# A change to a kernel

A Trainium2 kernel in Tile for eight cores. Each change is traced through the code before it is run; then its result is given, and at the end why.

## The inputs

From the reference program:

~~~python
D_MODEL = 1024
BATCH = 1
SEQ = 512
DEPTH = 1
EPS = 1e-6
N_SUB = 3
D_FF = 2816
CHUNK = 64
HG_HEADS = 4
HG_DK = 128
HG_DV = 128
HG_QK = HG_HEADS * HG_DK
HG_WIDTH = HG_HEADS * HG_DV
GLA_HEADS = 4
GLA_DK = 64
GLA_DV = 128
GLA_K = GLA_HEADS * GLA_DK
GLA_V = GLA_HEADS * GLA_DV
GLA_RANK = 16
GLA_NORMALIZER = 16.0
IN_SPLITS = (HG_QK, HG_QK, HG_WIDTH, HG_WIDTH,
             GLA_K, GLA_K, GLA_V, GLA_V, GLA_RANK,
             D_MODEL, D_MODEL)
IN_WIDTH = sum(IN_SPLITS)
IN_OFFSETS = tuple(int(o) for o in np.cumsum(IN_SPLITS)[:-1])
kernel_name = 'hybrid_hgrn2_gla_macaron_adaln'
_drawn_inputs = setup_float32
def setup_float32(seed: int = 0) -> dict:
    key = jax.random.key(0)
    ks = jax.random.split(key, 20)
    D = D_MODEL
    def w(k, shape, fan_in, s=1.0):
        return jax.random.normal(k, shape, jnp.float32) * (s * fan_in ** -0.5)
    return {
        'x': jax.random.normal(ks[0], (BATCH, SEQ, D), jnp.float32),
        'c': jax.random.normal(ks[1], (BATCH, D), jnp.float32),
        'w_ada': w(ks[2], (DEPTH, D, N_SUB * 3 * D), D, 0.5),
        'b_ada': 0.02 * jax.random.normal(ks[3], (DEPTH, N_SUB * 3 * D), jnp.float32),
        'norm_gains': 1.0 + 0.02 * jax.random.normal(ks[4], (DEPTH, N_SUB, D), jnp.float32),
        'ffn1_w_in': w(ks[5], (DEPTH, D, 2 * D_FF), D),
        'ffn1_w_down': w(ks[6], (DEPTH, D_FF, D), D_FF),
        'w_in_mix': w(ks[7], (DEPTH, D, IN_WIDTH), D),
        'w_gk_up': w(ks[8], (DEPTH, GLA_RANK, GLA_K), GLA_RANK),
        'b_gk_up': 0.1 * jax.random.normal(ks[9], (DEPTH, GLA_K), jnp.float32),
        'lb_logits': 0.5 * jax.random.normal(ks[10], (DEPTH + 1, HG_QK), jnp.float32),
        'hg_norm': 1.0 + 0.02 * jax.random.normal(ks[11], (DEPTH, HG_DV), jnp.float32),
        'gla_norm': 1.0 + 0.02 * jax.random.normal(ks[12], (DEPTH, GLA_DV), jnp.float32),
        'w_up_hg': w(ks[13], (DEPTH, HG_WIDTH, D), HG_WIDTH),
        'w_up_gla': w(ks[14], (DEPTH, GLA_V, D), GLA_V),
        'w_out': w(ks[15], (DEPTH, D, D), D),
        'ffn2_w_in': w(ks[16], (DEPTH, D, 2 * D_FF), D),
        'ffn2_w_down': w(ks[17], (DEPTH, D_FF, D), D_FF),
        'final_norm': 1.0 + 0.02 * jax.random.normal(ks[18], (D,), jnp.float32),
    }
def setup_float32(seed=0):
    import zlib
    import numpy as np
    out = dict(_drawn_inputs(seed))
    spreads = {}
    factors = {'b_ada': 3.137,
     'norm_gains': 8.0,
     'b_gk_up': 8.0,
     'lb_logits': 8.0,
     'hg_norm': 8.0,
     'gla_norm': 8.0,
     'final_norm': 2.906}
    for name, (base, spread) in spreads.items():
        noise = np.random.default_rng([zlib.crc32(name.encode()), seed]).standard_normal(out[name].shape)
        drawn = base * np.exp(spread * noise) if base else spread * noise
        out[name] = __import__('jax').numpy.asarray(drawn.astype(out[name].dtype))
    for name, factor in factors.items():
        out[name] = (out[name] * factor).astype(out[name].dtype)
    return out
def setup_inputs():
    return {k: jnp.asarray(v).astype(jnp.bfloat16) for k, v in setup_float32(0).items()}
~~~

## The kernel

This version passes the check below. Parts that the changes do not touch are left out, as marked.

~~~python
import numpy as np
import ml_dtypes
from concourse import bass, mybir
BF = mybir.dt.bfloat16
F32 = mybir.dt.float32
I32 = mybir.dt.int32
ACT = mybir.ActivationFunctionType
OP = mybir.AluOpType
NC = 8
EPS = 1e-6
LEVELS = (64, 32, 16, 8, 4, 2, 1, 128)
def input_shard_spec():
# ... lines 13 to 33 left out
def _level_masks():
    m = np.zeros((128, 8, 2, 64), np.float32)
    s = np.arange(128)
    for i, l in enumerate(LEVELS[:7]):
# ... lines 38 to 43 left out
def _decay_sums():
    m = np.zeros((128, 10, 128), np.float32)
    s = np.arange(128)
    for i, l in enumerate(LEVELS[:7]):
# ... lines 48 to 55 left out
def kernel(tc, ins, outs):
    nc = tc.nc
    out = outs[0]
    G = [list(range(NC))]
    H = 2
    T = 512 // H
    W = T // NC
    class Ordered:
        def __init__(self, eng):
            self._eng = eng
        def __getattr__(self, name):
            f = getattr(self._eng, name)
            def call(*a, **k):
                r = f(*a, **k)
                return tc.keep_in_program_order(r) if hasattr(r, "ins") else r
            return call
    V, S, PE, GP = Ordered(nc.vector), Ordered(nc.scalar), Ordered(nc.tensor), Ordered(nc.gpsimd)
    SP = Ordered(nc.sync)
    pid = nc.partition_id()
    hi = pid >> 2
    j4 = pid & 3
    core_tab = nc.inline_tensor(_core_table(), name="core_tab")
    mask_tab = nc.inline_tensor(_level_masks().astype(ml_dtypes.bfloat16), name="mask_tab")
    sum_tab = nc.inline_tensor(_decay_sums().astype(ml_dtypes.bfloat16), name="sum_tab")
    eye_tab = nc.inline_tensor(np.eye(128, dtype=np.float32).astype(ml_dtypes.bfloat16), name="eye_tab")
    import contextlib
    with contextlib.ExitStack() as es:
        cp = es.enter_context(tc.sbuf_pool(name="const", bufs=1))
        wk = es.enter_context(tc.sbuf_pool(name="work", bufs=2))
        wp = es.enter_context(tc.sbuf_pool(name="wp", bufs=1))
        at = es.enter_context(tc.sbuf_pool(name="attn", bufs=1))
        pp = es.enter_context(tc.psum_pool(name="ps", bufs=8))
        def ptile(shape, dt=F32):
            return pp.tile(shape, dt, name="bank", tag="bank")
        m0_all = cp.tile([128, 8, 16], F32, name="m0_all")
        mg_all = cp.tile([128, 8, 8], F32, name="mg_all")
        m1_all = cp.tile([128, 8, 16], F32, name="m1_all")
        m2_all = cp.tile([128, 8, 32], F32, name="m2_all")
        hall = [[cp.tile([128, 8, 8, W], BF, name=f"hall{s}_{h}") for h in range(H)] for s in range(3)]
        red = [[[cp.tile([128, 8, 4, W], BF, name=f"red{s}_{h}_{q}") for q in range(2)] for h in range(H)] for s in range(3)]
        yall = [cp.tile([128, 8, T], BF, name=f"yall{h}") for h in range(H)]
        recvs = [m0_all, mg_all, m1_all, m2_all] + [t for r in hall for t in r] + [t for r in red for a in r for t in a] + yall
        ident = cp.tile([128, 128], BF, name="ident")
        vecA = cp.tile([96, 128], BF, name="vecA")
        vecB = cp.tile([16, 128], BF, name="vecB")
        cT = cp.tile([128, 1], BF, name="cT")
        xin = cp.tile([2 * W, 1024], BF, name="xin")
        ctab = cp.tile([128, 8], F32, name="ctab")
# ... lines 104 to 114 stand in the diff
        V.memset(vecB[:], 0.0)
        GP.dma_start(out=ctab[:], in_=core_tab[bass.ds(pid, 1), :, :].rearrange("o p c -> (o p) c"))
        chain = []
        def needs(d, e):
            tc.add_manual_dep(d.ins, e.ins.name, mybir.DependencyInfo(mybir.DependencyClass.Sync, mybir.DependencyReason.DATA), reason="pace")
        def wload(o, i, depth=2, after=None):
            d = SP.dma_start(out=o, in_=i)
            if after is not None:
                needs(d, after)
            if len(chain) >= depth:
                needs(d, chain[-depth])
            chain.append(d)
# ... lines 127 to 129 left out
        def load_ffn_in(name, w1, depth, pieces=((0, 0), (0, 1), (1, 0), (1, 1)), after=None):
            src = ins[name + "_w_in"][0].rearrange("(k p) n -> p k n", p=128)
            for gu, kk in pieces:
                wload(w1[:, 4 * kk:4 * kk + 4, gu, :], src[:, 4 * kk:4 * kk + 4, bass.ds(pid * 352 + gu * 2816, 352)], depth, after)
        def load_down(name, wd, depth=2):
            src = ins[name + "_w_down"][0]
# ... lines 136 to 141 left out
        mix = ins["w_in_mix"][0].rearrange("(k p) n -> p k n", p=128)
        wq = cp.tile([128, 8, 128], BF, name="wq")
        wf = cp.tile([128, 8, 128], BF, name="wf")
        wv = cp.tile([128, 8, 128], BF, name="wv")
        wg = cp.tile([128, 8, 128], BF, name="wg")
        wr = cp.tile([128, 8, 2, 128], BF, name="wr")
# ... lines 148 to 150 left out
        wout = cp.tile([128, 1024], BF, name="wout")
        def load_rest(after):
            SP.dma_start(out=vecB[0:8, :], in_=ins["final_norm"].rearrange("(k p) -> k p", p=128))
            SP.dma_start(out=vecB[8:10, :], in_=ins["lb_logits"][:, bass.ds(j4 * 128, 128)])
            SP.dma_start(out=vecB[10:11, 0:64], in_=ins["b_gk_up"][:, bass.ds(j4 * 64, 64)])
            SP.dma_start(out=vecB[11:12, :], in_=ins["hg_norm"][:, :])
            SP.dma_start(out=vecB[12:13, :], in_=ins["gla_norm"][:, :])
            SP.dma_start(out=wgku[:], in_=ins["w_gk_up"][0, :, bass.ds(j4 * 64, 64)])
            wload(wada[:, 2048:3072], ins["w_ada"][0, :, 2048:3072], 3, after)
            load_down("ffn1", w1dn, 3)
            wload(wada[:, 3072:5120], ins["w_ada"][0, :, 3072:5120], 3)
# ... lines 162 to 171 left out
            wload(wq[:, :, 0:64], mix[:, :, bass.ds(qo, 64)])
            wload(wq[:, :, 64:128], mix[:, :, bass.ds(q2, 64)])
            halves(wg, go)
            halves(wv, vo)
            wload(msum[:], sum_tab[:, :, :])
            for i in range(2):
                halves(wr[:, :, i, :], pid * 128 + 3600 + 1024 * i)
            for i in range(2):
                wload(wada[:, 5120 + 2048 * i:7168 + 2048 * i], ins["w_ada"][0, :, 5120 + 2048 * i:7168 + 2048 * i])
            wload(lmask[:], mask_tab[:, :, :, :].rearrange("p l g t -> p l (g t)"))
            wload(wup[:, 0:4, :], ins["w_up_hg"][0].rearrange("(h p) n -> p h n", p=128))
            wload(wup[:, 4:8, :], ins["w_up_gla"][0].rearrange("(h p) n -> p h n", p=128))
            wload(wout[:], ins["w_out"][0])
        def load_ffn2():
            w2in = ffn_in_tile("ffn2", wp, offset=0)
            w2dn = wp.tile([128, 3, 1024], BF, name="ffn2_dn", offset=11264)
            load_ffn_in("ffn2", w2in, 2)
            load_down("ffn2", w2dn)
            return w2in, w2dn
        ones_d = cp.tile([128, 128], BF, name="ones_d")
        ones_v = cp.tile([128, 128], BF, name="ones_v")
        epsc = cp.tile([128, 1], F32, name="epsc")
        onec = cp.tile([128, 1], F32, name="onec")
        GP.memset(ones_d[:], 1.0 / 1024)
        GP.memset(ones_v[:], 1.0 / 128)
        V.memset(epsc[:], EPS)
        V.memset(onec[:], 1.0)
        with tc.collective(replica_groups=G, shared_outs=[t[:] for t in recvs], sems=4 + 3 * H + 3 * H * 2 + 2 * H) as cc:
            semi = [0]
            def bcast(o, i, **kw):
                s = cc.sems[semi[0]]
# ... lines 203 to 217 stand in the diff
                    PE.matmul(ps[:], lhsT=ident[:], rhs=src, start=True, stop=True)
            vA = cp.tile([128, 96], F32, name="vA")
            vA8 = cp.tile([128, 72], F32, name="vA8")
            csil = cp.tile([128, 1], BF, name="csil")
            csg = cp.tile([128, 1], F32, name="csg")
            sigmoid(csg[:], cT[:], [128, 1], cp, "c")
            V.tensor_tensor(csil[:], csg[:], cT[:], OP.mult)
            tpA = ptile([128, 96], BF)
            PE.transpose(tpA[:], vecA[:], ident[0:96, 0:96])
            S.activation(vA8[:], tpA[:, 0:72], ACT.Copy, scale=0.125)
            V.tensor_copy(vA[:], tpA[:])
            modt = cp.tile([128, 72], F32, name="modt")
            gsc = cp.tile([128, 3, 8], F32, name="gsc")
            def cond(all_t, lo, n):
                mp = ptile([128, n])
                for j in range(n):
                    PE.matmul(mp[:, j:j + 1], lhsT=wada[:, 128 * (lo + j):128 * (lo + j) + 128], rhs=csil[:], start=True, stop=True)
                ms = cp.tile([128, n], F32, name=f"ms{lo}")
                done = V.tensor_tensor(ms[:], mp[:], vA8[:, lo:lo + n], OP.add)
                bcast(all_t[:], ms[:], repeat="R p j -> S p R j")
                return done
            def cond_sum(all_t, lo, n):
                V.tensor_reduce(out=modt[:, lo:lo + n], in_=all_t[:].rearrange("p r j -> p j r"), axis=mybir.AxisListType.X, op=OP.add)
            def make_gs(s):
                V.scalar_tensor_tensor(gsc[:, s, :], modt[:, 24 * s + 8:24 * s + 16], 1.0, vA[:, 72 + 8 * s:80 + 8 * s], op0=OP.add, op1=OP.mult)
            def half_gate(s):
                V.tensor_scalar(modt[:, 24 * s + 16:24 * s + 24], modt[:, 24 * s + 16:24 * s + 24], 0.5, None, OP.mult)
            load_ffn_in("ffn1", w1in, 2, ((0, 1), (1, 0)), cond(m0_all, 0, 16))
            xt = [cp.tile([128, 8, W], F32, name=f"xt{h}") for h in range(H)]
            tpx = ptile([128, 8, 2 * W], BF)
            for k in range(8):
                PE.transpose(tpx[:, k, :], xin[:, 128 * k:128 * k + 128], ident[0:2 * W, 0:2 * W])
# ... lines 250 to 252 left out
            def rstd_of(ms, n, tag):
                ln = wk.tile([128, n], F32, name="rs_ln" + tag)
                r = wk.tile([128, n], F32, name="rs_r" + tag)
                S.activation(ln[:], ms, ACT.Ln, bias=epsc[:])
                rs_done[0] = S.activation(r[:], ln[:], ACT.Exp, scale=-0.5)
                return r
            def norm_sq(h, src=None):
                sq = wk.tile([128, 8, W], BF, name="nsq")
                S.activation(sq[:], xt[h][:] if src is None else src, ACT.Square)
                return sq
            def norm_ms(sq):
                ms = ptile([128, W])
                for k in range(8):
                    PE.matmul(ms[:], lhsT=ones_d[:], rhs=sq[:, k, :], start=(k == 0), stop=(k == 7))
# ... lines 267 to 269 left out
            def norm_a(s, h):
                t1 = wk.tile([128, 8, W], F32, name="nt1")
                sq = norm_sq(h)
                GP.tensor_tensor(t1[:], xt[h][:], wide(gsc[:, s, :]), OP.mult)
                return t1, sq
            def norm_b(s, h, st):
                t1, sq = st
                r = rstd_of(norm_ms(sq)[:], W, "n")
                t2 = wk.tile([128, 8, W], F32, name="nt2")
                V.tensor_tensor(t2[:], t1[:], r[:].unsqueeze(1).to_broadcast([128, 8, W]), OP.mult)
                hb = wk.tile([128, 8, W], BF, name="nhb")
                V.tensor_tensor(hb[:], t2[:], wide(modt[:, 24 * s:24 * s + 8]), OP.add)
                if s == 1:
                    bcast(hall[s][h][:].rearrange("p a b c -> p (a b c)").rearrange("p (k r c) -> p k r c", k=8, r=8), hb[:], repeat="R p k c -> S p k R c")
                else:
                    bcast(hall[s][h][:], hb[:], repeat="R p k c -> S p R k c")
            def hmov(s, h, k):
                if s == 1:
                    return hall[s][h][:, k, :, :].rearrange("p r c -> p (r c)")
                return hall[s][h][:, :, k, :]
            def first_norms():
                sq = [norm_sq(h, tpx[:, :, h * W:(h + 1) * W]) for h in range(H)]
                cond_sum(m0_all, 0, 16)
                make_gs(0)
                ms = [norm_ms(sq[h]) for h in range(H)]
                warm(9, wada[:, 0:512])
                for h in range(H):
                    t1 = wk.tile([128, 8, W], F32, name="nt1")
                    V.tensor_tensor(t1[:], xt[h][:], wide(gsc[:, 0, :]), OP.mult)
# ... lines 299 to 301 left out
                    t2 = wk.tile([128, 8, W], F32, name="nt2")
                    V.tensor_tensor(t2[:], t1[:], r[:].unsqueeze(1).to_broadcast([128, 8, W]), OP.mult)
                    hb = wk.tile([128, 8, W], BF, name="nhb")
                    last = V.tensor_tensor(hb[:], t2[:], wide(modt[:, 0:8]), OP.add)
                    bcast(hall[0][h][:], hb[:], repeat="R p k c -> S p R k c")
                return last
            SZ = (128, 128, 96)
            def chunk_mm(s, h, w1, m, gu=None):
                z = SZ[m]
                halves = (0, 1) if gu is None else (1,)
                if gu is None:
                    gu = ptile([128, 2, T])
                for i in halves:
                    for k in range(8):
                        PE.matmul(gu[0:z, i, :], lhsT=w1[:, k, i, 128 * m:128 * m + z], rhs=hmov(s, h, k), start=(k == 0), stop=(k == 7))
                return gu
            def chunk_gate(s, h, w1, m):
                gu = ptile([128, 2, T])
                z = SZ[m]
                for k in range(8):
                    PE.matmul(gu[0:z, 0, :], lhsT=w1[:, k, 0, 128 * m:128 * m + z], rhs=hmov(s, h, k), start=(k == 0), stop=(k == 7))
                return gu
            def el1(gu, m):
                z = SZ[m]
# ... lines 326 to 333 stand in the diff
            def ffn_acts():
                return wk.tile([128, 3, T], BF, name="ffa")
            def reduce_send(s, h, mm):
                for q in range(2):
                    snd = wk.tile([128, 8, 4, W], BF, name="snd")
                    for d in range(2):
                        ps = ptile([128, 2, T])
                        for e in range(2):
                            mm(ps[:, e, :], 4 * q + 2 * d + e)
                        for e in range(2):
                            mD = 4 * q + 2 * d + e
                            gate = modt[:, 24 * s + 16 + mD:24 * s + 17 + mD]
                            dst = snd[:, :, 2 * d + e, :]
                            src = ps[:, e, :].rearrange("p (r c) -> p r c", r=8)
                            if e == 0:
                                S.activation(dst, src, ACT.Copy, scale=gate)
                            else:
                                V.tensor_scalar(dst, src, gate, None, OP.mult)
                    bcast(red[s][h][q][:], snd[:], rearrange="R p S k c -> S p R k c")
            def reduce_sum(s, h):
                for q in range(2):
                    ps = ptile([128, 4, W])
                    for r in range(8):
                        PE.matmul(ps[:], lhsT=ident[:], rhs=red[s][h][q][:, r], start=(r == 0), stop=(r == 7))
                    V.tensor_tensor(xt[h][:, 4 * q:4 * q + 4, :], xt[h][:, 4 * q:4 * q + 4, :], ps[:], OP.add)
            def ffn_down(s, h, acts, wd):
                def mm(ps, mD):
                    for m in range(3):
                        PE.matmul(ps, lhsT=wd[0:SZ[m], m, 128 * mD:128 * mD + 128], rhs=acts[0:SZ[m], m, :], start=(m == 0), stop=(m == 2))
                reduce_send(s, h, mm)
            vB = cp.tile([128, 16], F32, name="vB")
            cst = cp.tile([128, 8], F32, name="cst")
            def mix_prep():
                tpB = ptile([128, 128], BF)
                PE.transpose(tpB[:, 0:16], vecB[:], ident[0:16, 0:16])
                V.tensor_copy(vB[:], tpB[:, 0:16])
                d = wk.tile([128, 1], F32, name="lbd")
                e2 = wk.tile([128, 2], F32, name="lbe")
                V.tensor_tensor(d[:], vB[:, 8:9], vB[:, 9:10], OP.subtract)
                V.tensor_scalar(d[:], d[:], 80.0, -80.0, OP.min, OP.max)
                S.activation(e2[:, 0:1], d[:], ACT.Exp, scale=-1.0)
                S.activation(e2[:, 1:2], d[:], ACT.Exp)
                V.tensor_scalar(e2[:], e2[:], 1.0, None, OP.add)
                V.reciprocal(e2[:], e2[:])
                V.tensor_scalar(e2[:, 0:1], e2[:, 0:1], 1e-18, None, OP.max)
                V.tensor_scalar(cst[:, 0:1], e2[:, 0:1], ctab[:, 0:1], None, OP.mult)
                V.tensor_scalar(cst[:, 1:2], cst[:, 0:1], ctab[:, 1:2], None, OP.add)
                V.tensor_scalar(cst[:, 2:3], e2[:, 1:2], ctab[:, 0:1], None, OP.mult)
                V.tensor_scalar(cst[:, 3:4], vB[:, 10:11], ctab[:, 5:6], None, OP.mult)
                V.tensor_scalar(cst[:, 6:7], cst[:, 3:4], 40.0, None, OP.add)
                V.tensor_scalar(cst[:, 4:5], vB[:, 11:12], ctab[:, 0:1], None, OP.mult)
                V.tensor_scalar(cst[:, 5:6], vB[:, 12:13], ctab[:, 1:2], cst[:, 4:5], OP.mult, OP.add)
            lowT = cp.tile([16, 8, 128], BF, name="lowT")
            gku = cp.tile([16, 64], BF, name="gku")
            def mix_low():
                tpl = ptile([16, 8, 128], BF)
                for k in range(8):
                    PE.transpose(tpl[:, k, :], wlow[:, k, :], ident[:])
                S.activation(lowT[:], tpl[:], ACT.Copy)
                V.tensor_scalar(gku[:], wgku[:], ctab[0:16, 1:2], None, OP.mult)
            def mix_fold():
                we = ptile([128, 8, 64])
                for k in range(8):
                    PE.matmul(we[:, k, :], lhsT=lowT[:, k, :], rhs=gku[:], start=True, stop=True)
                GP.tensor_tensor(wf[:], wf[:], ctab[:, 0:1].unsqueeze(2).to_broadcast([128, 8, 128]), OP.mult)
                V.tensor_tensor(wf[:, :, 0:64], wf[:, :, 0:64], we[:], OP.add)
                V.tensor_scalar(sel[:, 0:64], ident[:, 64:128], ctab[:, 1:2], None, OP.mult)
                V.memset(sel[:, 64:128], 0.0)
            sel = cp.tile([128, 128], BF, name="sel")
            vtok = [cp.tile([128, 2, 128], BF, name=f"vtok{h}") for h in range(H)]
            k256 = cp.tile([128, T], BF, name="k256")
            def proj(w, h, o):
                for k in range(8):
                    PE.matmul(o, lhsT=w(k), rhs=hmov(1, h, k), start=(k == 0), stop=(k == 7))
            class St:
# ... lines 409 to 459 stand in the diff
                    dps = ptile([128, 2, T])
                    for g in range(2):
                        mv = msum[:, 6:9:2, :] if (j == 3 and g == 1) else msum[:, 2 * j:2 * j + 2, :]
                        PE.matmul(dps[:, :, 128 * g:128 * g + 128], lhsT=lat[:, g, :], rhs=mv, start=True, stop=True)
                    S.activation(m.ee[:, 2 * j:2 * j + 2, :], dps[:], ACT.Exp)
                dx = ptile([128, T])
                for g in range(2):
                    both = g == h
                    PE.matmul(dx[:, 128 * g:128 * g + 128], lhsT=lat[:, g, :], rhs=msum[:, 7 + h, :], start=True, stop=not both)
# ... lines 469 to 520 stand in the diff
                    PE.matmul(o[:, 128 * g:128 * g + 128], lhsT=vtok[h][:, g, :], rhs=m.sdm[:, g, :], start=(g == 0), stop=False)
                if h == 1:
# ... lines 523 to 557 stand in the diff
                sq = norm_sq(h)
                GP.tensor_tensor(t1[:], xt[h][:], wide(vB[:, 0:8]), OP.mult)
                return t1, sq
            def final_b(h, st):
                t1, sq = st
                r = rstd_of(norm_ms(sq)[:], W, "n")
                fb = wk.tile([128, 8, W], BF, name="fb")
                V.tensor_tensor(fb[:], t1[:], r[:].unsqueeze(1).to_broadcast([128, 8, W]), OP.mult)
                return fb
            def final_t(h, fb):
                tp = ptile([128, 2, 128], BF)
                for k in range(8):
                    j = k // 2
                    PE.transpose(tp[W * j:W * j + W, k % 2, :], fb[:, k, :], ident[:], tile_position=(0, W * j))
                ob = wk.tile([128, 256], BF, name="ob")
                V.tensor_copy(ob[:], tp[:])
                return ob
            def final_send(h, ob):
                oall = hall[0][h][:].rearrange("p a b c -> p a (b c)")
                bcast(oall, ob[:], repeat="R p c -> S p R c")
            def final_store(h):
                oall = hall[0][h][:].rearrange("p a b c -> p a (b c)")
                for j in range(4):
                    eng = SP if j % 2 == 0 or h == 0 else S
                    eng.dma_start(out=out[0, h * T:(h + 1) * T, 256 * j:256 * j + 256].rearrange("(r t) c -> t r c", t=W),
                                  in_=oall[W * j:W * j + W, :, :])
            last = first_norms()
            load_rest(last)
# ... lines 586 to 599 stand in the diff
            half_gate(0)
# ... lines 601 to 609 stand in the diff
            nA = norm_a(1, 0)
            gu = chunk_gate(0, 1, w1in, 2)
            norm_b(1, 0, nA)
# ... lines 613 to 655 stand in the diff
            nB = norm_a(2, 1)
            gu = chunk_gate(2, 0, w2in, 1)
            norm_b(2, 1, nB)
            el2(e0, aA, 0)
            chunk_mm(2, 0, w2in, 1, gu)
            e1 = el1(gu, 1)
            e2 = el1(chunk_mm(2, 0, w2in, 2), 2)
            el2(e1, aA, 1)
            gu = chunk_mm(2, 1, w2in, 0)
            el2(e2, aA, 2)
            e0 = el1(gu, 0)
            ffn_down(2, 0, aA, w2dn)
            el2(e0, aB, 0)
            e1 = el1(chunk_mm(2, 1, w2in, 1), 1)
            reduce_sum(2, 0)
            fA = final_a(0)
            gu = chunk_gate(2, 1, w2in, 2)
            fb = final_b(0, fA)
            el2(e1, aB, 1)
            chunk_mm(2, 1, w2in, 2, gu)
            e2 = el1(gu, 2)
            ob0 = final_t(0, fb)
            final_send(0, ob0)
            el2(e2, aB, 2)
            ffn_down(2, 1, aB, w2dn)
# ... lines 681 to 686 left out
~~~

## The check

Each version is built for the chip and then run in the instruction-level simulator with its race detector on. The run must end, and the outputs must be finite and agree with the reference within bounds. A version can fail by a data race, a semaphore race, a deadlock, NaN or inf, wrong values, a read of memory that it has not written, or a refusal by the build. The simulator fills memory that was never written with NaN and refuses most reads of bytes that still belong to an earlier tile. Tile gives a tile its slot at its first write; tiles of one tag take their slots in the order in which the code first writes them, while other ready work may be reordered; a deadlock over slots is found when the kernel is built. The race detector takes semaphore waits and drains, with what follows from them, as order. Queue order serves between TensorE's matmuls and transposes, except in the row-tile case below; on another engine it does not order a compute instruction's write after an earlier compute instruction's read, whatever the distance. It also counts as data races, when nothing orders them, two engines on one PSUM bank and 32-partition quadrant, reads included; two matmuls from different row tiles of one tiling mode into one bank and quadrant; and two Pool instructions in which different Q7 cores both read or both write the same 16 partitions, the cores being counted from each operand's start partition. A wait on an engine's compute instruction covers its earlier compute instructions. Most reads of SBUF or PSUM bytes last written under another tensor's name are refused, padding included.

## Change 1, to the kernel above

~~~diff
--- before.py
+++ after.py
@@ -104,11 +104,11 @@
         lmask = cp.tile([128, 8, 128], BF, name="lmask")
         msum = cp.tile([128, 10, 128], BF, name="msum")
         wada = wp.tile([128, 9216], BF, name="wada", offset=0)
-        S.dma_start(out=cT[:], in_=ins["c"][0, :].rearrange("(p o) -> p o", o=1))
-        SP.dma_start(out=wada[:, 0:2048], in_=ins["w_ada"][0, :, 0:2048])
-        S.dma_start(out=ident[:], in_=eye_tab[:, :])
-        S.dma_start(out=vecA[0:72, :], in_=ins["b_ada"][0, :].rearrange("(j p) -> j p", p=128))
-        S.dma_start(out=vecA[72:96, :], in_=ins["norm_gains"][0].rearrange("s (k p) -> (s k) p", p=128))
+        SP.dma_start(out=cT[:], in_=ins["c"][0, :].rearrange("(p o) -> p o", o=1))
+        S.dma_start(out=wada[:, 0:2048], in_=ins["w_ada"][0, :, 0:2048])
+        SP.dma_start(out=ident[:], in_=eye_tab[:, :])
+        SP.dma_start(out=vecA[0:72, :], in_=ins["b_ada"][0, :].rearrange("(j p) -> j p", p=128))
+        SP.dma_start(out=vecA[72:96, :], in_=ins["norm_gains"][0].rearrange("s (k p) -> (s k) p", p=128))
         S.preload_act_table_set("natural_log_exp_and_others")
         for h in range(H):
             GP.dma_start(out=xin[h * W:(h + 1) * W, :], in_=ins["x"][0, bass.ds(pid * W + h * T, W), :])
@@ -203,15 +203,19 @@
                 semi[0] += 1
                 inc = cc.remote_dma_broadcast_einops(o, i, remote_sem=s, **kw)
                 cc.wait_inc(s, inc, acquire=[o])
+            def clamp(dst, x):
+                V.tensor_scalar(dst, x, -40.0, None, OP.max)
+            def sig_of(dst, c, t):
+                S.activation(t, c, ACT.Exp, scale=-1.0)
+                S.activation(t, t, ACT.Ln, bias=onec[0:t.shape[0]])
+                S.activation(dst, t, ACT.Exp, scale=-1.0)
             def sigmoid(dst, x, shape, pool, tag, z=128, xc=None):
                 cl = pool.tile(shape, F32, name="sgm" + tag)
                 c = cl[0:z]
                 if xc is None:
                     xc = c
-                V.tensor_scalar(xc, x, -40.0, None, OP.max)
-                S.activation(c, xc, ACT.Exp, scale=-1.0)
-                S.activation(c, c, ACT.Ln, bias=onec[0:z])
-                S.activation(dst, c, ACT.Exp, scale=-1.0)
+                clamp(xc, x)
+                sig_of(dst, xc, c)
             def warm(n, src):
                 ps = ptile([128, 512])
                 for i in range(n):
@@ -326,8 +330,9 @@
                 sl = wk.tile([128, T], F32, name="ffs")
                 tt = wk.tile([128, T], F32, name="fft")
                 sigmoid(sl[0:z, :], gu[0:z, 0, :], [128, T], wk, "f", z, tt[0:z])
-                V.tensor_tensor(tt[0:z], tt[0:z], gu[0:z, 1, :], OP.mult)
-                return sl, tt
+                tu = wk.tile([128, T], F32, name="ffu")
+                V.tensor_tensor(tu[0:z], tt[0:z], gu[0:z, 1, :], OP.mult)
+                return sl, tu
             def el2(st, acts, m):
                 z = SZ[m]
                 V.tensor_tensor(acts[0:z, m, :], st[0][0:z, :], st[1][0:z], OP.mult)
@@ -409,51 +414,64 @@
                 pass
             def wt(name, dt=F32, shape=(128, T)):
                 return at.tile(list(shape), dt, name=name)
-            def mix_z(h):
-                m = St()
+            def z_mm(m, h):
                 m.z = ptile([128, T])
                 proj(lambda k: wf[:, k, :], h, m.z[:])
+            def z_el(m, h):
                 m.u, m.w1 = wt("u"), wt("w1")
+                m.E, m.L, m.sig, m.lw = wt("E"), wt("L"), wt("sig"), wt("lw")
                 V.tensor_scalar(m.u[:], m.z[:], cst[:, 3:4], -40.0, OP.add, OP.max)
-                m.E, m.L, m.sig, lw = wt("E"), wt("L"), wt("sig"), wt("lw")
                 S.activation(m.E[:], m.u[:], ACT.Exp, scale=-1.0)
                 S.activation(m.L[:], m.E[:], ACT.Ln, bias=onec[:])
                 S.activation(m.sig[:], m.L[:], ACT.Exp, scale=-1.0)
-                S.activation(lw[:], m.sig[:], ACT.Ln, scale=cst[:, 2:3], bias=cst[:, 1:2])
+                S.activation(m.lw[:], m.sig[:], ACT.Ln, scale=cst[:, 2:3], bias=cst[:, 1:2])
                 V.tensor_scalar(m.w1[:], m.z[:], cst[:, 6:7], 0.0, OP.add, OP.min)
-                m.qg = ptile([128, 2, T])
-                proj(lambda k: wq[:, k, :], h, m.qg[:, 0, :])
-                m.qraw = wt("qraw", BF)
-                V.tensor_copy(m.qraw[:], m.qg[:, 0, :])
-                V.tensor_tensor(m.w1[:], m.L[:], m.w1[:], OP.subtract)
-                m.la = wt("la", BF)
-                V.scalar_tensor_tensor(m.la[:], m.w1[:], ctab[:, 4:5], lw[:], op0=OP.mult, op1=OP.add)
                 m.kt = wt("kt")
                 GP.tensor_tensor(m.kt[:], m.E[:], m.sig[:], OP.mult)
-                proj(lambda k: wg[:, k, :], h, m.qg[:, 1, :])
-                m.qs = wt("qs", F32, (128, 2, T))
-                sigmoid(m.qs[:], m.qg[:], [128, 2, T], at, "q")
-                return m
-            def mix_v(m, h):
-                vps = ptile([128, 2, 128])
+            def q_mm(m, h):
+                m.q = ptile([128, T])
+                proj(lambda k: wq[:, k, :], h, m.q[:])
+            def la_el(m, h):
+                V.tensor_tensor(m.w1[:], m.L[:], m.w1[:], OP.subtract)
+                m.qraw, m.qcl = wt("qraw", BF), wt("qcl")
+                V.tensor_copy(m.qraw[:], m.q[:])
+                m.la = wt("la", BF)
+                V.scalar_tensor_tensor(m.la[:], m.w1[:], ctab[:, 4:5], m.lw[:], op0=OP.mult, op1=OP.add)
+                clamp(m.qcl[:], m.q[:])
+            def q_el(m, h):
+                sig_of(m.qcl[:], m.qcl[:], m.u[:])
+            def g_mm(m, h):
+                m.g = ptile([128, T])
+                proj(lambda k: wg[:, k, :], h, m.g[:])
+                m.gr = wt("gr", F32, (128, 3, T))
+            def g_cl(m, h):
+                clamp(m.gr[:, 0, :], m.g[:])
+            def r_mm(m, h):
+                m.r = ptile([128, 2, T])
+                for i in range(2):
+                    proj(lambda k: wr[:, k, i, :], h, m.r[:, i, :])
+            def r_cl(m, h):
+                clamp(m.gr[:, 1:3, :], m.r[:])
+            def g_sig(m, h):
+                m.sg = wt("sg")
+                sig_of(m.sg[:], m.gr[:, 0, :], m.u[:])
+                V.scalar_tensor_tensor(m.sg[:], m.sg[:], cst[:, 5:6], m.gr[:, 0, :], op0=OP.mult, op1=OP.mult)
+            def r_sig(m, h):
+                sig_of(m.gr[:, 1:3, :], m.gr[:, 1:3, :], m.gr[:, 1:3, :])
+            def v_mm(m, h):
+                m.v = ptile([128, 2, 128])
                 for g in range(2):
                     for k in range(8):
-                        PE.matmul(vps[:, g, :], lhsT=hall[1][h][:, k, 4 * g:4 * g + 4, :].rearrange("p r c -> p (r c)"), rhs=wv[:, k, :], start=(k == 0), stop=(k == 7))
-                S.activation(vtok[h][:], vps[:], ACT.Copy)
-            def mix_r(m, h):
-                m.rp = ptile([128, 2, T])
-                for i in range(2):
-                    proj(lambda k: wr[:, k, i, :], h, m.rp[:, i, :])
-            def mix_r_el(m, h):
-                m.rg = wk.tile([128, 2, T], F32, name="rg")
-                sigmoid(m.rg[:], m.rp[:], [128, 2, T], wk, "r")
-            def mix_tr(m, h):
+                        PE.matmul(m.v[:, g, :], lhsT=hall[1][h][:, k, 4 * g:4 * g + 4, :].rearrange("p r c -> p (r c)"), rhs=wv[:, k, :], start=(k == 0), stop=(k == 7))
+            def v_el(m, h):
+                S.activation(vtok[h][:], m.v[:], ACT.Copy)
+            def tr(m, h):
                 tp = ptile([128, 2, 128], BF)
                 for g in range(2):
                     PE.transpose(tp[:, g, :], m.la[:, 128 * g:128 * g + 128], ident[:])
                 m.lat = wt("lat", BF, (128, 2, 128))
                 V.tensor_copy(m.lat[:], tp[:])
-            def mix_dd(m, h):
+            def dd(m, h):
                 lat = m.lat
                 m.ee = wt("ee", BF, (128, 9, T))
                 for j in (2, 3, 0, 1):
@@ -469,52 +487,54 @@
                     if both:
                         PE.matmul(dx[:, 128 * g:128 * g + 128], lhsT=lat[:, 1 - g, :], rhs=msum[:, 9, :], start=False, stop=True)
                 S.activation(m.ee[:, 8, :], dx[:], ACT.Exp)
-            def mix_kq(m, h):
-                kps = ptile([128, T])
-                PE.matmul(kps[:], lhsT=sel[:], rhs=m.qraw[:], start=True, stop=True)
-                m.kb, m.qb, m.sg = wt("kb", BF), wt("qb", BF), wt("sg")
-                V.scalar_tensor_tensor(m.kb[:], m.kt[:], cst[:, 2:3], kps[:], op0=OP.mult, op1=OP.add)
-                V.tensor_scalar(m.qs[:, 0, :], m.qs[:, 0, :], ctab[:, 0:1], ctab[:, 2:3], OP.mult, OP.add)
-                V.tensor_tensor(m.qb[:], m.qs[:, 0, :], m.qg[:, 0, :], OP.mult)
-            def mix_scores(m, h):
-                kl, qr = wt("kl", BF, (128, 8, T)), wt("qr", BF, (128, 8, T))
+            def k_mm(m, h):
+                m.kps = ptile([128, T])
+                PE.matmul(m.kps[:], lhsT=sel[:], rhs=m.qraw[:], start=True, stop=True)
+            def kq_el(m, h):
+                m.kb, m.qb = wt("kb", BF), wt("qb", BF)
+                V.scalar_tensor_tensor(m.kb[:], m.kt[:], cst[:, 2:3], m.kps[:], op0=OP.mult, op1=OP.add)
+                V.tensor_scalar(m.qcl[:], m.qcl[:], ctab[:, 0:1], ctab[:, 2:3], OP.mult, OP.add)
+                V.tensor_tensor(m.qb[:], m.qcl[:], m.q[:], OP.mult)
+                m.kl, m.qr = wt("kl", BF, (128, 8, T)), wt("qr", BF, (128, 8, T))
                 m.sm = wt("sm", BF, (128, 8, 128))
+            def vec(m, half):
                 kbb = m.kb[:].unsqueeze(1).to_broadcast([128, 2, T])
                 qbb = m.qb[:].unsqueeze(1).to_broadcast([128, 2, T])
-                sd = ptile([128, 2, 128])
+                for j in (2 * half, 2 * half + 1):
+                    sl = slice(2 * j, 2 * j + 2)
+                    (GP if j == 0 else V).tensor_tensor(m.qr[:, sl, :], m.ee[:, sl, :], qbb, OP.mult)
+                    V.tensor_tensor(m.kl[:, sl, :], m.ee[:, sl, :], kbb, OP.mult)
+            def sc_mm(m, half):
+                sc = m.sc = ptile([128, 4, 128])
+                for i in range(4 * half, 4 * half + 4):
+                    l = LEVELS[i]
+                    if l == 128:
+                        PE.matmul(sc[:, i % 4, :], lhsT=m.kl[:, i, 0:128], rhs=m.qr[:, i, 128:256], start=True, stop=True)
+                        continue
+                    for g in range(2):
+                        PE.matmul(sc[:, i % 4, 64 * g:64 * g + 64], lhsT=m.kl[:, i, 128 * g:128 * g + 128],
+                                  rhs=m.qr[:, i, 128 * g:128 * g + 128].rearrange("p (n s l) -> p n s l", s=2, l=l)[:, :, 1, :], start=True, stop=True)
+            def mask(m, half):
+                V.tensor_tensor(m.sm[:, 4 * half:4 * half + 4, :], m.sc[:], lmask[:, 4 * half:4 * half + 4, :], OP.mult)
+            def sd_mm(m, h):
+                m.sd = ptile([128, 2, 128])
                 for g in range(2):
-                    PE.matmul(sd[:, g, :], lhsT=m.kb[:, 128 * g:128 * g + 128], rhs=m.qb[:, 128 * g:128 * g + 128], start=True, stop=True)
+                    PE.matmul(m.sd[:, g, :], lhsT=m.kb[:, 128 * g:128 * g + 128], rhs=m.qb[:, 128 * g:128 * g + 128], start=True, stop=True)
+            def sd_el(m, h):
                 m.sdm = wt("sdm", BF, (128, 2, 128))
-                V.tensor_tensor(m.sdm[:], sd[:], ident[:].unsqueeze(1).to_broadcast([128, 2, 128]), OP.mult)
-                for half in (1, 0):
-                    for j in (2 * half, 2 * half + 1):
-                        sl = slice(2 * j, 2 * j + 2)
-                        (GP if j == 0 else V).tensor_tensor(qr[:, sl, :], m.ee[:, sl, :], qbb, OP.mult)
-                        V.tensor_tensor(kl[:, sl, :], m.ee[:, sl, :], kbb, OP.mult)
-                    sc = ptile([128, 4, 128])
-                    for i in range(4 * half, 4 * half + 4):
-                        if LEVELS[i] == 128:
-                            PE.matmul(sc[:, i % 4, :], lhsT=kl[:, i, 0:128], rhs=qr[:, i, 128:256], start=True, stop=True)
-                        else:
-                            l = LEVELS[i]
-                            for g in range(2):
-                                PE.matmul(sc[:, i % 4, 64 * g:64 * g + 64], lhsT=kl[:, i, 128 * g:128 * g + 128],
-                                          rhs=qr[:, i, 128 * g:128 * g + 128].rearrange("p (n s l) -> p n s l", s=2, l=l)[:, :, 1, :], start=True, stop=True)
-                    if half == 1:
-                        if h == 0:
-                            V.tensor_tensor(k256[:], m.kb[:], m.ee[:, 8, :], OP.mult)
-                        else:
-                            qe = wt("qe", BF)
-                            V.tensor_tensor(qe[:], m.ee[:, 8, :], m.qb[:], OP.mult)
-                    V.tensor_tensor(m.sm[:, 4 * half:4 * half + 4, :], sc[:], lmask[:, 4 * half:4 * half + 4, :], OP.mult)
-                if h == 1:
-                    sx = ptile([128, 2, T])
-                    for g in range(2):
-                        PE.matmul(sx[:, g, :], lhsT=k256[:, 128 * g:128 * g + 128], rhs=qe[:], start=True, stop=True)
-                    m.sxb = wt("sxb", BF, (128, 2, T))
-                    S.activation(m.sxb[:], sx[:], ACT.Copy)
-                V.scalar_tensor_tensor(m.sg[:], m.qs[:, 1, :], cst[:, 5:6], m.qg[:, 1, :], op0=OP.mult, op1=OP.mult)
-            def mix_o(m, h):
+                V.tensor_tensor(m.sdm[:], m.sd[:], ident[:].unsqueeze(1).to_broadcast([128, 2, 128]), OP.mult)
+            def far(m, h):
+                if h == 0:
+                    GP.tensor_tensor(k256[:], m.kb[:], m.ee[:, 8, :], OP.mult)
+                    return
+                qe = wt("qe", BF)
+                V.tensor_tensor(qe[:], m.ee[:, 8, :], m.qb[:], OP.mult)
+                sx = ptile([128, 2, T])
+                for g in range(2):
+                    PE.matmul(sx[:, g, :], lhsT=k256[:, 128 * g:128 * g + 128], rhs=qe[:], start=True, stop=True)
+                m.sxb = wt("sxb", BF, (128, 2, T))
+                S.activation(m.sxb[:], sx[:], ACT.Copy)
+            def o_mm(m, h):
                 sm = m.sm
                 o = m.o = ptile([128, T])
                 for g in range(2):
@@ -523,35 +543,34 @@
                     for g in range(2):
                         PE.matmul(o[:], lhsT=vtok[0][:, g, :], rhs=m.sxb[:, g, :], start=False, stop=False)
                 PE.matmul(o[:, 128:256], lhsT=vtok[h][:, 0, :], rhs=sm[:, 7, :], start=False, stop=False)
-                for g in range(2):
-                    og = o[:, 128 * g:128 * g + 128]
-                    for i in (6, 5, 4, 3, 2, 1, 0):
+                for i in (6, 5, 4, 3, 2, 1, 0):
+                    for g in range(2):
+                        og = o[:, 128 * g:128 * g + 128]
                         PE.matmul(og.rearrange("p (n s l) -> p n s l", s=2, l=LEVELS[i])[:, :, 1, :], lhsT=vtok[h][:, g, :],
                                   rhs=sm[:, i, 64 * g:64 * g + 64], start=False, stop=(g == 1 and i == 0))
-            def mix_y(m, h):
-                o, sg = m.o, m.sg
+            def y_el(m, h):
                 sq = wk.tile([128, T], BF, name="osq")
-                S.activation(sq[:], o[:], ACT.Square)
+                S.activation(sq[:], m.o[:], ACT.Square)
                 ms = ptile([128, T])
                 PE.matmul(ms[:], lhsT=ones_v[:], rhs=sq[:], start=True, stop=True)
                 yt = wk.tile([128, T], F32, name="yt")
-                V.tensor_tensor(yt[:], o[:], sg[:], OP.mult)
+                V.tensor_tensor(yt[:], m.o[:], m.sg[:], OP.mult)
                 r = rstd_of(ms[:], T, "y")
                 yb = wk.tile([128, T], BF, name="yb")
                 V.tensor_tensor(yb[:], yt[:], r[:], OP.mult)
                 bcast(yall[h][:], yb[:], repeat="R p t -> S p R t")
-            def mix_out(m, h):
-                rg = m.rg
+            def up_mm(m, h):
                 up = ptile([128, 2, T])
                 for i in range(2):
                     for hd in range(4):
                         PE.matmul(up[:, i, :], lhsT=wup[:, 4 * i + hd, :], rhs=yall[h][:, 4 * i + hd, :], start=(hd == 0), stop=(hd == 3))
                 mg = wk.tile([128, 2, T], F32, name="mg")
-                V.tensor_tensor(mg[:], up[:], rg[:], OP.mult)
-                mb = wk.tile([128, T], BF, name="mb")
-                V.tensor_tensor(mb[:], mg[:, 0, :], mg[:, 1, :], OP.add)
+                V.tensor_tensor(mg[:], up[:], m.gr[:, 1:3, :], OP.mult)
+                m.mb = wk.tile([128, T], BF, name="mb")
+                V.tensor_tensor(m.mb[:], mg[:, 0, :], mg[:, 1, :], OP.add)
+            def out_mm(m, h):
                 def mm(ps, mD):
-                    PE.matmul(ps, lhsT=wout[:, 128 * mD:128 * mD + 128], rhs=mb[:], start=True, stop=True)
+                    PE.matmul(ps, lhsT=wout[:, 128 * mD:128 * mD + 128], rhs=m.mb[:], start=True, stop=True)
                 reduce_send(1, h, mm)
             def final_a(h):
                 t1 = wk.tile([128, 8, W], F32, name="nt1")
@@ -586,14 +605,14 @@
             aA, aB = ffn_acts(), ffn_acts()
             gu = chunk_mm(0, 0, w1in, 0)
             e0 = el1(gu, 0)
-            mix_prep()
             gu = chunk_mm(0, 0, w1in, 1)
+            el2(e0, aA, 0)
             e1 = el1(gu, 1)
-            el2(e0, aA, 0)
             gu = chunk_mm(0, 0, w1in, 2)
             cond(mg_all, 16, 8)
             e2 = el1(gu, 2)
             el2(e1, aA, 1)
+            mix_prep()
             gu = chunk_mm(0, 1, w1in, 0)
             el2(e2, aA, 2)
             cond_sum(mg_all, 16, 8)
@@ -601,9 +620,11 @@
             e0 = el1(gu, 0)
             ffn_down(0, 0, aA, w1dn)
             el2(e0, aB, 0)
+            mix_low()
             gu = chunk_mm(0, 1, w1in, 1)
             cond(m1_all, 24, 16)
             e1 = el1(gu, 1)
+            mix_fold()
             reduce_sum(0, 0)
             cond_sum(m1_all, 24, 16)
             make_gs(1)
@@ -613,43 +634,80 @@
             el2(e1, aB, 1)
             chunk_mm(0, 1, w1in, 2, gu)
             e2 = el1(gu, 2)
-            mix_low()
             el2(e2, aB, 2)
-            mix_fold()
             ffn_down(0, 1, aB, w1dn)
-            mA = mix_z(0)
-            mix_v(mA, 0)
+            A, B = St(), St()
+            z_mm(A, 0)
+            z_el(A, 0)
+            q_mm(A, 0)
+            la_el(A, 0)
+            g_mm(A, 0)
             reduce_sum(0, 1)
             nB = norm_a(1, 1)
-            mix_tr(mA, 0)
+            tr(A, 0)
+            q_el(A, 0)
+            v_mm(A, 0)
             norm_b(1, 1, nB)
-            mix_dd(mA, 0)
-            mix_kq(mA, 0)
-            mix_r(mA, 0)
-            mix_scores(mA, 0)
-            mix_r_el(mA, 0)
+            dd(A, 0)
+            k_mm(A, 0)
+            kq_el(A, 0)
+            v_el(A, 0)
+            g_cl(A, 0)
+            r_mm(A, 0)
+            vec(A, 1)
+            sc_mm(A, 1)
+            mask(A, 1)
+            z_mm(B, 1)
+            vec(A, 0)
+            z_el(B, 1)
+            sc_mm(A, 0)
+            sd_mm(A, 0)
+            far(A, 0)
+            mask(A, 0)
+            sd_el(A, 0)
+            q_mm(B, 1)
+            r_cl(A, 0)
+            g_sig(A, 0)
+            o_mm(A, 0)
+            la_el(B, 1)
+            y_el(A, 0)
+            g_mm(B, 1)
+            tr(B, 1)
+            q_el(B, 1)
+            v_mm(B, 1)
+            dd(B, 1)
+            k_mm(B, 1)
+            kq_el(B, 1)
+            r_sig(A, 0)
+            v_el(B, 1)
+            g_cl(B, 1)
             cond(m2_all, 40, 32)
-            mB = mix_z(1)
-            mix_o(mA, 0)
-            mix_y(mA, 0)
-            mix_v(mB, 1)
-            mix_tr(mB, 1)
-            mix_dd(mB, 1)
+            w2in, w2dn = load_ffn2()
+            up_mm(A, 0)
+            vec(B, 1)
+            sc_mm(B, 1)
             cond_sum(m2_all, 40, 32)
             make_gs(2)
             half_gate(2)
-            w2in, w2dn = load_ffn2()
-            mix_kq(mB, 1)
-            mix_r(mB, 1)
-            mix_out(mA, 0)
-            mix_scores(mB, 1)
-            mix_r_el(mB, 1)
-            mix_o(mB, 1)
-            mix_y(mB, 1)
+            out_mm(A, 0)
+            mask(B, 1)
+            vec(B, 0)
+            sc_mm(B, 0)
+            sd_mm(B, 1)
+            far(B, 1)
+            r_mm(B, 1)
+            mask(B, 0)
+            sd_el(B, 1)
+            r_cl(B, 1)
+            g_sig(B, 1)
+            o_mm(B, 1)
             reduce_sum(1, 0)
             nA = norm_a(2, 0)
+            y_el(B, 1)
             norm_b(2, 0, nA)
-            mix_out(mB, 1)
+            r_sig(B, 1)
+            up_mm(B, 1)
+            out_mm(B, 1)
             aA, aB = ffn_acts(), ffn_acts()
             e0 = el1(chunk_mm(2, 0, w2in, 0), 0)
             reduce_sum(1, 1)
~~~

### Trace

1. Hunks in order.
 - Startup loads: `wada[:, 0:2048]` moves to the ACT queue; `cT`, `ident` and `vecA` move to SP.
 - `sigmoid` is split into `clamp` and `sig_of`; the math is unchanged and the scratch becomes the caller's argument.
 - `el1`: new `wk` tile `ffu` receives the product.
 - Mixer: `mix_*` is cut into small pieces. The `attn` pool gains tags `qcl` and `gr` ([128,3,T] F32) and loses `qs` and `sgmq`. `g_sig` and `q_el` use `m.u` as scratch. `rg` leaves `wk` for slices 1:3 of `gr`. The PSUM tile `qg` becomes `q` and `g`.
 - Scores and `o_mm`: `vec`, `sc_mm`, `mask`, `sd_*` and `far` are separate; the level loop in `o_mm` is outermost.
 - `y_el`, `up_mm`, `out_mm`: `mb` moves onto `m`.
 - Schedule: `mix_prep`, `mix_low` and `mix_fold` move, and the calls for `A` and `B` are interleaved.

2. Startup loads. Does the preload or a first use overtake a load? All destinations are Tile tiles, so the reader waits on the completion semaphore. The Trainium skill says SP and ACT queues run on the same 16 DMA engines, so only issue time changes. Every destination is still written under its own name.

3. `sig_of(dst, xc, c)` inside `sigmoid`: Exp reads `xc`, writes `c`; Ln in place on `c`; Exp into `dst`. The bias `onec[0:t.shape[0]]` has `t = cl[0:z]`, so z rows, as before. Operands are F32 in SBUF, legal on ACT.

4. `ffu`: `V.tensor_tensor(tu[0:z], tt[0:z], gu[0:z, 1, :], OP.mult)` has one PSUM input, which VectorE allows. With `bufs=2`, are three of them ever live? In the first FFN, e0 is consumed by `el2(e0, aA, 0)` before `e1 = el1(gu, 1)`, and e1 before the next chunk's `el1`. In the last part e1 and e2 are live after `el2(e0, aA, 0)`: two. That closes.

5. `mix_prep` later: does anything read `vB` or `cst` first? The first reader is `z_el(A, 0)` (`cst[:, 3:4]`), well after. `mix_low` and `mix_fold` still precede `ffn_down(0, 1)`; `lowT`, `gku` and `sel` are written before `z_mm` and `k_mm` read them, and `wf` is folded before `z_mm(A, 0)`.

6. Now the `attn` pool. `at = ...sbuf_pool(name="attn", bufs=1)` and `wt` calls `at.tile(list(shape), dt, name=name)` with no tag, so `wt("u")` for A and `wt("u")` for B share one slot. B's first write needs A's tile released, which depends on all of A's accessors. Since V, S, PE and GP are `Ordered` and each instruction goes through `tc.keep_in_program_order`, every accessor of A's tile must stand ahead of any instruction that needs B's tile on the same engine. The tags, one at a time:
 - `w1`, `L`, `lw`: A's last read is in `la_el(A, 0)`, before `z_el(B, 1)`.
 - `E`, `sig`: A's last read is the Pool product in `z_el(A, 0)`.
 - `kt`: last in `kq_el(A, 0)`, before `z_el(B, 1)`.
 - `qraw`, `qcl`, `la`: last in `k_mm`, `kq_el`, `tr` of A; B's first write is `la_el(B, 1)`, later.
 - `ee`, `kb`, `qb`: last in `far` and `sd_mm` of A; B writes from `dd(B, 1)` on.
 - `kl`, `qr`, `sm`, `sdm`: last in `sc_mm(A, 0)` and `o_mm(A, 0)`; B writes later.
 - `sg`: A's last read is `y_el(A, 0)`; B's first write is in `g_sig(B, 1)`.
 Left over: `u` and `gr`.

7. `u`. A's writers and readers: `z_el(A, 0)`, `q_el(A, 0)` (`sig_of(m.qcl[:], m.qcl[:], m.u[:])`), and `g_sig(A, 0)`: `sig_of(m.sg[:], m.gr[:, 0, :], m.u[:])`. Schedule as printed: `z_mm(B, 1)`, `vec(A, 0)`, `z_el(B, 1)`, `sc_mm(A, 0)`, ..., `r_cl(A, 0)`, `g_sig(A, 0)`. So `z_el(B, 1)` comes first.
 - VectorE `V.tensor_scalar(m.u[:], m.z[:], ...)` for B is the first write of B's `u`; it needs the slot, so it waits for A's `u` to be released.
 - That release waits for the three ScalarE activations of `g_sig(A, 0)` that touch A's `u`.
 - On ScalarE those stand behind `S.activation(m.E[:], m.u[:], ACT.Exp, scale=-1.0)` for B, which reads B's `u` and waits for the VectorE write.
 The circle closes: V (B's u) → release of A's u → S in `g_sig(A)` → S in `z_el(B)` → V (B's u). Could VectorE alone close it too? `r_cl(A, 0)` feeds A's `gr` to nothing that `g_sig` reads (slice 0 is from `g_cl`), so the ScalarE route carries the cycle, and it suffices. Could reordering help? The `Ordered` wrapper pins ScalarE's order, so no.

8. `gr`. A's uses: `g_cl(A, 0)`, `r_cl(A, 0)`, `g_sig(A, 0)`, `r_sig(A, 0)`, and finally `up_mm(A, 0)`: `V.tensor_tensor(mg[:], up[:], m.gr[:, 1:3, :], OP.mult)`. B's first write is `clamp(m.gr[:, 0, :], m.g[:])` in `g_cl(B, 1)`. The schedule has `r_sig(A, 0)`, `v_el(B, 1)`, `g_cl(B, 1)`, `cond(m2_all, 40, 32)`, `load_ffn2()`, `up_mm(A, 0)`. Both are VectorE: the clamp waits for the release, which waits for a later instruction of the same queue. That is a second, independent cycle. The tile() call itself in `g_mm(B, 1)` claims nothing, as the slot comes at first write; this does not move the write behind `up_mm(A, 0)`. The old code kept `rg` in `wk`, with two slots, where this overlap was harmless.

9. Remaining places, briefly. `o_mm`: the only `start=True` in the bank is the first matmul (g = 0); the others find clear bits or add, and the last of the loop (i = 0, g = 1) carries stop. Values match the old sum. `r_sig` with dst, c and t the same is an elementwise in-place chain. `far(A, 0)` on GP uses only SBUF operands (`kb`, `ee`, `k256`). `m.g` and `m.r` are one bank at most: 2*256*4 = 2048 bytes.

10. PSUM slots: tag `bank`, eight. Around `r_mm(A, 0)`: q is freed by `kq_el`, v by `v_el`, g by `g_cl`, leaving r, sc, then z(B), sc, sd, q(B): at most six. No PSUM circle shows in this stretch.

11. Weighing. Two circles over single-slot `attn` tags, `u` and `gr`, both on every schedule because the engine orders are pinned. They arise at build time, before any value is computed, so they come ahead of any fault that only the simulator would find. The forecast is a deadlock, found when the kernel is built, most likely first at B's `u` in `z_el(B, 1)`.

Verdict before the run: it deadlocks (chance of passing: 4 in 100).

### Result

The version deadlocked.

~~~text
concourse.bass_interp.DeadlockException: Deadlock detected!
Tile ffn2_in_1091 (needed by I-1093, InstDMACopy from kernel.py::69) is waiting for a slot of tag 'offset=0 bytes=11264 bufs=1 align_bytes=32' of pool 'wp' (bufs=1); live tiles on the bytes of that tag's free slots: wada_148.
Tile u_898 (needed by I-904, InstTensorScalarPtr from kernel.py::69) is waiting for a slot of tag 'u' (without tag= or offset=, a tile's tag is its name) of pool 'attn' (bufs=1); all of that tag's slots are held by u_713.
If the tiles on a line above must be live at the same time, raise bufs= for their tag or give some of them another tag.
If tiles on the same bytes must be live at the same time, give one of them other bytes, for example with offset= or a larger ring window.
Core 0, ins I-905, InstActivation from kernel.py::69 deadlocked waiting for instruction I-904, InstTensorScalarPtr from kernel.py::69 to complete in instruction I-905
Core 0, ins I-906, InstActivation from kernel.py::69 deadlocked waiting for instruction I-905, InstActivation from kernel.py::69 to complete in instruction I-906
Core 0, ins I-927, InstTensorTensor from kernel.py::69 deadlocked waiti
~~~

## Trying a fix

Step 7 found it: I-904 is B's clamp into u_898, u_713 is A's tile, I-905 and I-906 are B's activations. Step 8's `gr` circle gets mended too. The `ffn2_in_1091` line, waiting for wada_148, likely follows from the stall; I-927's line is cut.

~~~diff
--- before.py
+++ after.py
@@ -444,5 +444,5 @@
                 m.g = ptile([128, T])
                 proj(lambda k: wg[:, k, :], h, m.g[:])
-                m.gr = wt("gr", F32, (128, 3, T))
+                m.gr = wt(f"gr{h}", F32, (128, 3, T))
             def g_cl(m, h):
                 clamp(m.gr[:, 0, :], m.g[:])
@@ -455,5 +455,5 @@
             def g_sig(m, h):
                 m.sg = wt("sg")
-                sig_of(m.sg[:], m.gr[:, 0, :], m.u[:])
+                sig_of(m.sg[:], m.gr[:, 0, :], m.sg[:])
                 V.scalar_tensor_tensor(m.sg[:], m.sg[:], cst[:, 5:6], m.gr[:, 0, :], op0=OP.mult, op1=OP.mult)
             def r_sig(m, h):
~~~

A's last use of `u` becomes `q_el(A, 0)`, ahead of `z_el(B, 1)`; `gr0` and `gr1` no longer share a slot. The second `gr` costs 3 KiB per partition, but the change removed 12 KiB (`qs`, `sgmq`, two slots each of `rg` and `sgmr`) and added 6 KiB. PSUM stays below eight banks. The remaining risk is a fault that the build failure hid, in the moved preparation or the loads. Chance of passing: 83 in 100.

The patched version passed the check.

The run confirms that the two edits together clear the build and that no second fault shows in the check; the patched version was not run on a chip. Neither edit was tested alone. The patch leaves `load_ffn2()` and the last read of `wada` in `cond(m2_all, 40, 32)` where they were, so the `ffn2_in_1091` line was a result of the stall. The pool `ps` has eight one-bank slots, and the try's remark on PSUM rests on step 10, which counts the live ones over one stretch only; the patch does not change them. The patch cures the circle and keeps the interleaving, for 3 KiB per partition more of `gr`. B's first activation in `g_sig(B, 1)` now also waits for A's last read of `sg`. By the code, calling `g_cl(B, 1)` behind `up_mm(A, 0)` would also remove the `gr` circle; that was not run.

## Why change 1 failed

The rule that decides the case stands in the check's text: a tile gets its slot at its first write, so with one slot per tag the earlier tile's uses must all be able to finish before that write. `Ordered` fixes VectorE's and ScalarE's order by the calls.

Before the change, A's `u` was used in `mix_z(0)` alone, and the sigmoid scratch had a tag of its own, `sgmq`. `rg` lay in `wk`.

On a chip. The build stops while the instructions are being ordered, so no program exists and nothing reaches a chip.

The trace in hindsight. Step 7 decided it, and the passing run bears it out.

Step 4 is false in "and e1 before the next chunk's `el1`": in the first FFN `e2 = el1(gu, 2)` stands before `el2(e1, aA, 1)`, so e1 and e2 are live together there. That makes two against `bufs=2`, so its conclusion stands.

Step 5 names the wrong reader for `lowT` and `gku`: `mix_fold` reads them, and `z_mm` reads the folded `wf`. They are written in `mix_low`, which is called before `mix_fold`, so the order holds.

Step 8's second circle, over `gr`, follows from the code, but the printed message does not name it. The patched version lacks it, since each half now has its own `gr` tag. Step 8 is false in "where this overlap was harmless": in the old schedule `mix_out(mA, 0)` reads A's `rg` before `mix_r_el(mB, 1)` first writes B's, so there was no such overlap.

Step 6's "Left over: `u` and `gr`" passes over `lat`, which is harmless, since `dd(A, 0)` is called before `tr(B, 1)`. Whether `gr` alone would have stopped the build was not run.

To carry over. When calls on two halves are interleaved under pinned engine order, check for every single-slot tag that all of the first half's uses, scratch use included, can finish without waiting for the second half's first write. Calling them before that write is the simple way. A use called later closes a circle only if it stands on its engine behind the write, or if it or an instruction ahead of it on its engine waits for the write, directly or through other instructions and the order of their engines. With more slots, and no live tile of another tag on their bytes, a tile waits for a slot only while all of that tag's slots are held, and the same must then hold for at least one of the tiles that hold them.
